# A change to a kernel

A Trainium2 kernel in raw Bass. Each change is traced through the code before it is run; then its result is given, and at the end why.

## The inputs

From the reference program:

~~~python
D_MODEL = 1024
BATCH = 1
SEQ = 2048
DEPTH = 1
DEC_BATCH = 1
DEC_SEQ = 32
PAST_LEN = 256
CHUNK = 64
N_META = 16
META_PAD = (-N_META) % CHUNK
HEAD_DIM = 64
A_HEADS = D_MODEL // 128
A_KV_HEADS = A_HEADS // 4
A_GROUP = A_HEADS // A_KV_HEADS
WINDOW = 128
WIN_CHUNKS = WINDOW // CHUNK
B_HEADS = D_MODEL // 256
SB_BLOCK = 128
C_HEADS = D_MODEL // 256
C_DK = HEAD_DIM
C_DV = HEAD_DIM
CONV_W = 4
GDN_CHUNK = 64
D_A = A_HEADS * HEAD_DIM
D_KV_A = A_KV_HEADS * HEAD_DIM
D_B = B_HEADS * HEAD_DIM
D_C = C_HEADS * C_DV
D_MIX = D_A + D_B + D_C
C_CONV = C_HEADS * (2 * C_DK + C_DV)
N_IN = D_A + 2 * D_KV_A + 3 * D_B + C_CONV + 2 * C_HEADS + D_MIX
RMS_EPS = 1e-6
NEG = -1e30
kernel_name = "hybrid_stream_swa_sb_gdn_step"
_drawn_inputs = setup_inputs
def setup_inputs(seed: int = 0) -> dict:
    key = jax.random.key(seed)
    ks = jax.random.split(key, 20)
    f32 = jnp.float32
    win_rows = min(WINDOW, PAST_LEN)
    nrm = lambda k, shape, scale: scale * jax.random.normal(k, shape, f32)
    dt = jnp.exp(jax.random.uniform(ks[15], (DEPTH, C_HEADS), f32, math.log(1e-3), math.log(1e-1)))
    return {
        'x_prompt': nrm(ks[0], (BATCH, SEQ, D_MODEL), 1.0),
        'x_sample': nrm(ks[1], (DEC_BATCH, DEC_SEQ, D_MODEL), 1.0),
        'cache_a_k': nrm(ks[2], (DEPTH, DEC_BATCH, win_rows, A_KV_HEADS, HEAD_DIM), 1.0),
        'cache_a_v': nrm(ks[3], (DEPTH, DEC_BATCH, win_rows, A_KV_HEADS, HEAD_DIM), 1.0),
        'cache_b_k': nrm(ks[4], (DEPTH, DEC_BATCH, PAST_LEN, B_HEADS, HEAD_DIM), 1.0),
        'cache_b_v': nrm(ks[5], (DEPTH, DEC_BATCH, PAST_LEN, B_HEADS, HEAD_DIM), 1.0),
        'state_c_conv': nrm(ks[6], (DEPTH, DEC_BATCH, CONV_W - 1, C_CONV), 1.0),
        'state_c_ssm': nrm(ks[7], (DEPTH, DEC_BATCH, C_HEADS, C_DK, C_DV), 0.1),
        'meta_tokens': nrm(ks[8], (N_META, D_MODEL), 1.0),
        'norm_pre': 1.0 + nrm(ks[9], (DEPTH, D_MODEL), 0.02),
        'norm_post': 1.0 + nrm(ks[10], (DEPTH, D_MODEL), 0.02),
        'w_in': nrm(ks[11], (DEPTH, D_MODEL, N_IN), D_MODEL ** -0.5),
        'w_out': nrm(ks[12], (DEPTH, D_MIX, D_MODEL), D_MIX ** -0.5),
        'sinks_a': nrm(ks[13], (DEPTH, A_HEADS), 0.5),
        'conv_c': nrm(ks[14], (DEPTH, CONV_W, C_CONV), CONV_W ** -0.5),
        'a_log_c': jnp.log(jax.random.uniform(ks[16], (DEPTH, C_HEADS), f32, 1.0, 16.0)),
        'dt_bias_c': dt + jnp.log(-jnp.expm1(-dt)),
        'onorm_c': 1.0 + nrm(ks[17], (DEPTH, C_DV), 0.02),
    }
def setup_inputs(seed=0):
    import zlib
    import numpy as np
    out = dict(_drawn_inputs(seed))
    spreads = {}
    factors = {}
    for name, (base, spread) in spreads.items():
        noise = np.random.default_rng([zlib.crc32(name.encode()), seed]).standard_normal(out[name].shape)
        drawn = base * np.exp(spread * noise) if base else spread * noise
        out[name] = __import__('jax').numpy.asarray(drawn.astype(out[name].dtype))
    for name, factor in factors.items():
        out[name] = (out[name] * factor).astype(out[name].dtype)
    return out
~~~

## The kernel

This version passes the check below. Parts that the changes do not touch are left out, as marked.

~~~python
from contextlib import ExitStack
import numpy as np
import concourse.bass as bass
from concourse import mybir
F32 = mybir.dt.float32
F32R = mybir.dt.float32r
BF16 = mybir.dt.bfloat16
ALU = mybir.AluOpType
ACT = mybir.ActivationFunctionType
AX = mybir.AxisListType
P = 128
D = 1024
KT = D // P
SEQ, NMETA, NSAMP, PAST, WIN = 2048, 16, 32, 256, 128
CH = 64
# ... lines 16 to 18 left out
SROW = ROW0 + SEQ
TILES = -(-(SROW + NSAMP) // P)
T = TILES * P
LAST = TILES - 1
SP0 = SROW - LAST * P
AH, AKV, BH, CHD = 8, 2, 4, 4
AG = AH // AKV
QA, KA, VA, QB, KB, VB, XC = 0, 512, 640, 768, 1024, 1280, 1536
AB, ZZ = 2304, 2312
VAW, VBW, ABW = 128, 256, 8
RV = VAW + VBW + ABW
SCALE = HD ** -0.5
NEG = -1e30
LN_EXP = "natural_log_exp_and_others"
BLOCKS = [(512 * b, min(512, T - 512 * b)) for b in range(-(-T // 512))]
NBLK = len(BLOCKS)
SWAPPED = 3
BT = 3
CW = BT * P
CBLOCKS = [(CW * b, min(CW, T - CW * b)) for b in range(-(-T // CW))]
NB = len(CBLOCKS)
SBLOCKS = [(max(PAD, CW * b), min(CW * (b + 1), SROW + NSAMP) - max(PAD, CW * b)) for b in range(NB)]
RAWZ = KT
LEVELS = 6
C_ID, C_TRI, C_BLK, C_LO, C_HI = 0, 128, 256, 384, 512
C_CTRI, C_CID, C_LVL = 640, 640 + CH, 640 + 2 * CH
# ... lines 45 to 51 stand in the diff
    same = r[:, None] // CH == r[None, :] // CH
    cf = np.zeros((P, NCF), np.float32)
    cf[:, C_ID:C_ID + P] = np.eye(P)
    cf[:, C_TRI:C_TRI + P] = same & (r[:, None] <= r[None, :])
    cf[:, C_BLK:C_BLK + P] = same
    cf[:, C_LO:C_LO + P] = (r < CH)[:, None]
    cf[:, C_HI:C_HI + P] = (r >= CH)[:, None]
    j, i = r[:, None] % CH, np.arange(CH)[None, :]
    cf[:, C_CTRI:C_CTRI + CH] = j <= i
    cf[:, C_CID:C_CID + CH] = j == i
    for lv in range(LEVELS):
        s = 1 << lv
        cf[:, C_LVL + lv * CH:C_LVL + (lv + 1) * CH] = (j // (2 * s) == i // (2 * s)) & (j % (2 * s) < s) & (i % (2 * s) >= s)
    cf[:, C_EPS] = 1e-6
    cf[:, C_ONE] = 1.0
    cb = np.zeros((P, NCB), np.float32)
    cb[:, M_ID:M_ID + P] = np.eye(P)
# ... lines 69 to 75 stand in the diff
    return cf, cb
def stream_layer(nc, io):
    top = ExitStack()
    with top:
        top.enter_context(nc.allow_non_contiguous_dma(reason="short vectors turned onto the partitions"))
        scope = [0]
        def fresh(name):
            scope[0] += 1
            return f"{name}_{scope[0]}"
        def sb(name, shape, dt=F32, st=top):
            return st.enter_context(nc.sbuf_tensor(fresh(name), shape, dt))
        def pb(name, shape, st):
            return st.enter_context(nc.psum_tensor(fresh(name), shape, F32))
        def sem(name, st):
            return nc.alloc_semaphore(name=fresh(name))
        cf = sb("cf", [P, NCF])
        cb = sb("cb", [P, NCB], BF16)
        base = sb("base", [P, KT // 2, T])
        base_flat = base[:, :, :].rearrange("p k t -> p (k t)")
        w_raw = base_flat[:, 0:KT * D].rearrange("p (k n) -> p k n", k=KT)
# ... lines 96 to 99 left out
        bcols = slice(VAW, VAW + VBW)
        new = slice(SP0, SP0 + NSAMP)
        mix, uT, sz, hs, cv = io["mix"], io["uT"], io["sz"], io["hs"], io["cv"]
        ident = cf[:, C_ID:C_ID + P]
        identb = cb[:, M_ID:M_ID + P]
        eps = cf[:, C_EPS:C_EPS + 1]
        one = cf[:, C_ONE:C_ONE + 1]
# ... lines 107 to 112 left out
        def rows_and_conv(cx, acc, side, begun):
# ... lines 114 to 118 left out
            AT = SROW - CBLOCKS[NB - 1][0]
            assert CBLOCKS[NB - 1][1] == AT + 2 * NSAMP
# ... lines 121 to 124 left out
            with ExitStack() as st:
# ... lines 126 to 147 left out
                ends = sb("ends", [P, NC, 3 + NSAMP], st=st)
# ... lines 149 to 158 left out
                (consts_in, taps_in, vectors_kept, vectors_turned, tails_turned, tails_copied, small_in, masks_in, cb_in, s0_in, zeroed, halo_zero, zero_ready, zero_out, w_high, w_low, sq_done, ln_done, rstd_done,
                 scaled, turned, kept, high, low, row_ready, row_kept, acc_ready, raw_kept, tapped, tap, halo_kept, copied, sample_tap, tail_kept, state_kept,
                 conv_done, sig_done, silu_done, squared, ss_ready, ss_ln, rn_done, normed, gate_v, gate_s, sums, out_done) = (
                     sem(n, st) for n in names)
                x_in = [sem(f"x_in{i}", st) for i in range(2)]
                w_raw_in = [sem(f"w_raw_in{i}", st) for i in range(2)]
                split_out = [sem(f"split_out{i}", st) for i in range(2 * BT)]
                cv_out = [sem(f"cv_out{c}", st) for c in range(NC)]
# ... lines 167 to 174 left out
                def split_weights(j):
                    if j < 2:
                        k = slice(j * KT // 2, (j + 1) * KT // 2)
                        return wv_hi[:, k], wv_lo[:, k]
                    return side.w[:, j - 2, 0], side.w[:, j - 2, 1]
                def in_block(n):
                    return (n // BT) % 2, slice(n % BT * P, n % BT * P + P)
# ... lines 182 to 189 left out
                with nc.Block() as block:
                    @block.sync
                    def _(sp):
                        def load_x(n):
# ... lines 194 to 200 left out
                            elif n == LAST:
                                sp.wait_ge(zeroed, 2)
                                sp.dma_start(xin[0:SP0, s, :], xp[SEQ - SP0:SEQ, :]).then_inc(x_in[s], 16)
                                sp.dma_start(xin[SP0:SP0 + NSAMP, s, :], io["x_sample"][0]).then_inc(x_in[s], 16)
                            else:
                                sp.dma_start(xin[:, s, :], xp[n * P - CH:(n + 1) * P - CH, :]).then_inc(x_in[s], 32)
                        def load_weights(j):
# ... lines 208 to 210 left out
                            if j < 2:
                                for c0, at, width in ((VA, 0, VAW), (VB, VAW, VBW), (AB, VAW + VBW, ABW)):
                                    sp.dma_start(to[:, :, at:at + width], w_in[:, j * KT // 2:(j + 1) * KT // 2, c0:c0 + width]).then_inc(w_raw_in[j % 2], 16)
                            else:
                                sp.dma_start(to, w_in[:, :, XC + (j - 2) * P:XC + (j - 1) * P]).then_inc(w_raw_in[j % 2], 48)
                        def store_split(n):
                            s, part = in_block(n)
                            sp.wait_ge(low, n + 1)
                            for a, h_ in enumerate((h_hi, h_lo)):
                                sp.dma_start(hs[a, :, :, n * P:(n + 1) * P].rearrange("k p t -> p k t"), h_[:, s, :, part].bitcast(F32)).then_inc(
# ... lines 221 to 228 left out
                        for c in (slice(C_ID, C_ID + P), slice(C_EPS, NCF)):
# ... lines 230 to 256 left out
                        b0 = slice(VAW, VAW + VBW)
                        stores = [(rows("p_b_v")[0:NMETA, :], vrow[PAD:CH, 0, b0]),
# ... lines 259 to 261 left out
                                  (rows("s_b_v"), vrow[SP0:SP0 + NSAMP, LAST, b0]),
                                  (rows("p_a_v")[0:WIN - SP0, :], vrow[SP0:P, LAST - 1, 0:VAW]),
                                  (rows("p_a_v")[WIN - SP0:WIN, :], vrow[0:SP0, LAST, 0:VAW]),
                                  (rows("s_a_v")[WIN - NSAMP:WIN, :], vrow[SP0:SP0 + NSAMP, LAST, 0:VAW]),
                                  (rows("s_a_v")[0:WIN - NSAMP, :], rows("cache_a_v")[NSAMP:WIN, :]),
                                  (rows("s_a_k")[0:WIN - NSAMP, :], rows("cache_a_k")[NSAMP:WIN, :])]
                        for q in range(UNITS + NC + 1):
# ... lines 269 to 283 left out
                            if q == 10:
                                sp.wait_ge(zero_ready, 1)
                                for scratch, tiles in ((uT, 9), (sz, KT)):
                                    for c0, w in ((0, PAD), (SROW + NSAMP, T - SROW - NSAMP)):
# ... lines 288 to 312 left out
                    def _(pool):
                        pool.memset(xin[0:CH, 0, :], 0.0).then_inc(zeroed, 1)
                        pool.dma_start(cb[:, :], io["cb"]).then_inc(cb_in, 16)
# ... lines 316 to 327 left out
                        for b in range(NB):
                            for c in range(NC):
                                silu(NC * b + c)
                            if b == NB - 4:
                                pool.wait_ge(silu_done, NC * (b + 1))
                                pool.wait_ge(turned, 2 * (LAST - 1))
                                pool.memset(xin[SP0 + NSAMP:P, LAST % 2, :], 0.0).then_inc(zeroed, 1)
# ... lines 335 to 337 left out
                    def _(act):
# ... lines 339 to 346 left out
                        def split_high(n):
# ... lines 348 to 352 left out
                            act.activation(h_hi[:, s, :, part], hf, ACT.Copy).then_inc(high, 1)
# ... lines 354 to 409 left out
                        def gate_sums():
# ... lines 411 to 413 left out
                            for c in range(2):
                                for par in range(2):
                                    half = slice(par * CH, par * CH + CH)
# ... lines 417 to 460 left out
                    def _(dve):
# ... lines 462 to 464 left out
                        def keep(n):
                            if n:
                                dve.wait_ge(low, n)
                            for half in range(2):
                                k = slice(half * KT // 2, (half + 1) * KT // 2)
                                dve.wait_ge(turned, 2 * n + half + 1)
                                dve.tensor_tensor(hf[:, k], tp[:, half], gpre[:, k].unsqueeze(2).to_broadcast([P, KT // 2, P]), ALU.mult).then_inc(kept, 1)
                        def split_low(n):
                            s, part = in_block(n)
                            dve.wait_ge(high, n + 1)
                            dve.tensor_tensor(h_lo[:, s, :, part], hf, h_hi[:, s, :, part].bitcast(F32), ALU.subtract).then_inc(low, 1)
# ... lines 476 to 482 left out
                        def taps_of(u):
# ... lines 484 to 492 left out
                            if b == NB - 1:
                                dve.tensor_copy(ends[:, c, :], x[:, AT:AT + 3 + NSAMP]).then_inc(copied, 1)
# ... lines 495 to 498 left out
                        def sample_rows():
                            ys = y[(NB - 1) % 2][:, :, AT:AT + NSAMP]
                            part = y[(NB - 1) % 2][:, :, AT + NSAMP:AT + 2 * NSAMP]
# ... lines 502 to 509 left out
                            dve.tensor_tensor(ys, ends[:, :, 3:3 + NSAMP], tap_of(3), ALU.mult).then_inc(sample_tap, 1)
                            dve.wait_ge(state_kept, 1)
                            for t in range(3):
                                dve.wait_ge(sample_tap, 2 * t + 1)
                                dve.tensor_tensor(part, ends[:, :, t:t + NSAMP], tap_of(t), ALU.mult).then_inc(sample_tap, 1)
                                dve.wait_ge(sample_tap, 2 * t + 2)
                                dve.tensor_tensor(ys, ys, part, ALU.add).then_inc(sample_tap, 1)
                            dve.wait_ge(sample_tap, 7)
                            dve.memset(part, 0.0).then_inc(conv_done, 1)
# ... lines 519 to 531 left out
                        def gates_second():
# ... lines 533 to 540 left out
                            dve.memset(gate_g[SP0 + NSAMP:P, LAST, :], 0.0).then_inc(gate_v, 1)
# ... lines 542 to 597 left out
                    def _(pe):
                        def turn(n):
                            pe.wait_ge(scaled, n + 1)
                            for half in range(2):
                                if n:
                                    pe.wait_ge(kept, 2 * n - 1 + half)
                                for k in range(KT // 2):
                                    at = (half * KT // 2 + k) * P
                                    last = pe.transpose(tp[:, half, k, :], xin[:, n % 2, at:at + P], ident)
                                last.then_inc(turned, 1)
                        def row(n):
                            s, part = in_block(n)
# ... lines 610 to 641 left out
                        pe.transpose(gsum[:, 0, 0:KT + 7 * NC], small[0:KT + 7 * NC, :], ident[0:KT + 7 * NC, 0:KT + 7 * NC]).then_inc(vectors_turned, 1)
# ... lines 643 to 648 left out
                        for q in range(UNITS + NC):
# ... lines 650 to 665 left out
                            if q == UNITS + 2:
                                pe.wait_ge(tail_kept, 2)
                                pe.transpose(tp[0:6 * NC, 0, 0, :], tails[:, :, :, :].rearrange("p a w c -> p (a w c)"), ident).then_inc(tails_turned, 1)
# ... lines 669 to 673 left out
        class SideProjection:
            def __init__(self, st, acc, tiles, sizes):
# ... lines 676 to 710 left out
                self.w_in_slot = [sem(f"side_w_in{i}", st) for i in range(2)]
                self.rows_in = [sem(f"side_rows_in{i}", st) for i in range(2)]
                self.w_high, self.w_low = sem("side_w_high", st), sem("side_w_low", st)
                self.acc_ready, self.staged = (sem(n, st) for n in ("side_acc_ready", "side_staged"))
                self.stored = [sem(f"side_stored{i}", st) for i in range(2)]
# ... lines 716 to 757 left out
            def load(self, sp, t):
                if t >= len(self.tiles):
                    return
                at, segs = 0, self.tiles[t][0]
                if t >= 2:
                    sp.wait_ge(self.w_low, t - 1)
                for c0, width in segs:
                    sp.dma_start(self.raw[:, t % 2, :, at:at + width], w_in[:, :, c0:c0 + width]).then_inc(self.w_in_slot[t % 2], 32 // len(segs))
# ... lines 766 to 782 left out
        def delta_net(cx, side, begun):
            with ExitStack() as st:
# ... lines 785 to 791 left out
                tg, dec, at, xt0, xc, rr, vn, oo, osq = (carve(4, CH) for _ in range(9))
# ... lines 793 to 799 left out
                prev_in, diff_done, first_zero, first_in = (sem(n, st) for n in ("prev_in", "diff_done", "first_zero", "first_in"))
# ... lines 801 to 817 left out
                (tg_ready, dec_ready, dec_done, rows_ready, v_kept, rows_kept, kq_ready, at_ready, qk_ready, level,
                 xt0_ready, x_turned, xh_kept, y_ready, y_kept, z_ready, x_new, xt_ready, ks_ready, r_ready, vn_ready, vn_kept,
                 ds_ready, state_ready, o_ready, o_sum, o_squared, o_rss, o_ln, o_rstd, o_scaled, o_normed, ot_ready, ot_kept,
                 onorm_in, out_done, o_part, tile_in, o_stored) = (sem(n, st) for n in names)
                lvl = lambda l: cf[:, C_LVL + l * CH:C_LVL + (l + 1) * CH]
                by_bank = lambda ap: ap.rearrange("p (a b) i -> p b a i", b=2)
                part = lambda b: slice(b * CH, (b + 1) * CH)
# ... lines 825 to 837 left out
                with nc.Block() as block:
# ... lines 839 to 849 left out
                    def _(pool):
# ... lines 851 to 867 left out
                        for m in range(TILES + 1):
                            if m < TILES:
                                pool.wait_ge(at_ready, 4 * m + 4)
                                for l in range(LEVELS):
# ... lines 872 to 875 left out
                                    pool.tensor_tensor(atl[:, l], at[:, :, :], wide(lvl(l), 4), ALU.mult).then_inc(level, 1)
# ... lines 877 to 901 left out
                    def _(pe):
# ... lines 903 to 954 left out
                        def read_state(c):
# ... lines 956 to 962 left out
                            for h in range(4):
                                half = slice((h % 2) * CH, (h % 2) * CH + CH)
# ... lines 965 to 969 left out
                        def new_values(c):
# ... lines 971 to 977 left out
                            half = slice(at0, at0 + CH)
# ... lines 979 to 981 left out
                        def update_state(c):
                            m, at0 = c // 2, (c % 2) * CH
                            half = slice(at0, at0 + CH)
                            pe.wait_ge(vn_kept, c + 1)
                            for h in range(4):
                                o = (h // 2) * HD
                                last = pe.matmul(b_ds[(h % 2) * CH:(h % 2) * CH + CH, o:o + HD], kd[half, m % 2, h], vn[half, h],
                                                 start=True, stop=True)
                            last.then_inc(ds_ready, 1)
                        def outputs(c):
                            m, half = c // 2, part(c % 2)
                            pe.wait_ge(vn_kept, c + 1)
                            for h in range(4):
                                last = pe.matmul(b_vn[half, 1, h], qk[half, m % 2, h], vn[half, h], start=True, stop=True)
                            last.then_inc(o_ready, 1)
                        def outputs_transposed(m):
                            pe.wait_ge(o_normed, m + 1)
                            for a in range(2):
                                last = pe.transpose(b_ot[:, a * P:(a + 1) * P],
                                                    oo[:, 2 * a:2 * a + 2, :].rearrange("p h v -> p (h v)"), ident)
# ... lines 1002 to 1042 left out
                    def _(act):
# ... lines 1044 to 1059 left out
                        def previous_rows():
                            for to in (slice(1, 113), slice(113, P)):
# ... lines 1062 to 1103 left out
                    def _(dve):
                        flat = lambda ap: ap.rearrange("p h i -> p (h i)")
                        def products(m):
# ... lines 1107 to 1110 left out
                            for h in range(4):
                                dve.scalar_tensor_tensor(out=at[:, h, :], in0=b_kq[:, h % 2, h // 2, 1], scalar=cx["beta"][:, m, h:h + 1],
                                                         in1=dec[:, h, :], op0=ALU.mult, op1=ALU.mult).then_inc(at_ready, 1)
                            if m >= 2:
                                dve.wait_ge(o_ready, 2 * (m - 1))
# ... lines 1116 to 1146 left out
                        def residual(c):
                            m, at0 = c // 2, (c % 2) * CH
                            half = slice(at0, at0 + CH)
# ... lines 1150 to 1153 left out
                            for h in range(4):
                                o = 2 * HD + (h // 2) * HD
                                dve.scalar_tensor_tensor(out=rr[half, h], in0=b_s[half, h % 2, o:o + HD], scalar=cx["neg_eg"][half, m, h:h + 1],
                                                         in1=vr[half, m % 2, h], op0=ALU.mult, op1=ALU.add).then_inc(r_ready, 1)
                        def values(c):
                            m, at0 = c // 2, (c % 2) * CH
                            half = slice(at0, at0 + CH)
                            dve.wait_ge(vn_ready, c + 1)
                            if c >= 2:
                                dve.wait_ge(o_ready, c - 1)
                            dve.tensor_tensor(vn[half], b_vn[half, 0], cx["beta"][half, m, :].unsqueeze(2).to_broadcast([CH, 4, HD]),
# ... lines 1165 to 1171 left out
                        def finish(m):
                            dve.wait_ge(o_ready, 2 * m + 2)
# ... lines 1174 to 1224 left out
        def a_key_stores(m):
            pk = io["p_a_k"][0, 0].rearrange("t h d -> t (h d)")
            sk = io["s_a_k"][0, 0].rearrange("t h d -> t (h d)")
            if m == LAST - 1:
                return [(pk[0:WIN - SP0, :], slice(SP0, P))]
            return [(pk[WIN - SP0:WIN, :], slice(0, SP0)), (sk[WIN - NSAMP:WIN, :], slice(SP0, SP0 + NSAMP))]
        def b_key_stores(m):
            pk = io["p_b_k"][0, 0].rearrange("t h d -> t (h d)")
            sk = io["s_b_k"][0, 0].rearrange("t h d -> t (h d)")
            if m == 0:
                return [(pk[0:P - PAD, :], slice(PAD, P))]
            if m == LAST:
                return [(pk[m * P - PAD:m * P - PAD + SP0, :], slice(0, SP0)), (sk, slice(SP0, SP0 + NSAMP))]
            return [(pk[m * P - PAD:(m + 1) * P - PAD, :], slice(0, P))]
        def window_attention():
            with ExitStack() as st:
                kc = sb("kc", [P, P], st=st)
                vc = sb("vc", [P, P], st=st)
                kcT = sb("kcT", [P, P], st=st)
                nsink, psink = (sb(n, [P, 2, AG], st=st) for n in ("nsink", "psink"))
                krow = sb("krow", [P, 2, P], st=st)
                pr = sb("pr", [P, 4, AG, 2 * P], st=st)
                pt = sb("pt", [P, 2, 2, AG, P], st=st)
                mx, nm, den, se, rd = (sb(n, [P, 4, AG], st=st) for n in ("mx", "nm", "den", "se", "rd"))
                b_sc = pb("b_sc", [P, 2, AG, 2 * P], st)
                b_pt = pb("b_pt", [P, 2, AG, P], st)
                b_o = pb("b_o", [P, 2, AG, P], st)
                names = ("cache_in turned kct_kept nsink_ready scores_ready max_ready bias_ready exp_done sink_biased sink_exp "
                         "den_ready recip_ready normed pt_ready pt_kept_act pt_kept_dve o_ready o_kept "
                         "swapped krow_turned krow_kept krow_out").split()
                (cache_in, turned, kct_kept, nsink_ready, scores_ready, max_ready, bias_ready, exp_done, sink_biased, sink_exp,
                 den_ready, recip_ready, normed, pt_ready, pt_kept_act, pt_kept_dve, o_ready, o_kept,
                 swapped, krow_turned, krow_kept, krow_out) = (sem(n, st) for n in names)
                spilled = [sem(f"spilled{b}", st) for b in range(NBLK)]
                PIECES = [1, 2, 4, 8, 12, TILES]
                u_in = [sem(f"u_in{i}", st) for i in range(len(PIECES) - 1)]
# ... lines 1261 to 1269 stand in the diff
                    d = slice(j * HD, (j + 1) * HD)
                    if m == 0:
                        return [(vA[:, 0, d], slice(0, P), 0)]
                    if m == TILES:
                        new = slice(SP0, SP0 + NSAMP)
                        return [(vc[:, d], slice(0, P), 0), (vA[new, LAST, d], new, WIN)]
                    return [(vA[:, m - 1, d], slice(0, P), 0), (vA[:, m, d], slice(0, P), P)]
                with nc.Block() as block:
                    @block.sync
                    def _(sp):
                        def load_piece(i):
                            rows = slice(PIECES[i] * P if i else 0, PIECES[i + 1] * P)
                            sp.dma_start(reg[:, 0:5, rows], uT[0:5, :, rows].rearrange("k p t -> p k t")).then_inc(u_in[i], 16)
                        load_piece(0)
                        sp.dma_start(kc[:, :], io["cache_a_k"][0, 0].rearrange("t h d -> t (h d)")).then_inc(cache_in, 16)
                        sp.dma_start(vc[:, :], io["cache_a_v"][0, 0].rearrange("t h d -> t (h d)")).then_inc(cache_in, 16)
                        for i in range(1, len(PIECES) - 1):
                            load_piece(i)
                        for b in range(SWAPPED):
                            c0, w = BLOCKS[b]
                            sp.wait_ge(o_kept, 4 * b + 5)
                            sp.dma_start(mix[0:4, :, c0:c0 + w].rearrange("k p t -> p k t"), reg[:, 0:4, c0:c0 + w]).then_inc(spilled[b], 16)
                            sp.dma_start(reg[:, 4:6, c0:c0 + w], uT[7:9, :, c0:c0 + w].rearrange("k p t -> p k t")).then_inc(swapped, 16)
                            sp.wait_ge(spilled[b], 16)
                            sp.dma_start(reg[:, 0:2, c0:c0 + w], uT[5:7, :, c0:c0 + w].rearrange("k p t -> p k t")).then_inc(swapped, 16)
                        sp.wait_ge(swapped, 32 * SWAPPED)
                        sp.wait_ge(krow_kept, 1)
                        for n, m in enumerate((LAST - 1, LAST)):
                            for dst, part in a_key_stores(m):
                                sp.dma_start(dst, krow[part, n, :]).then_inc(krow_out, 16)
                        sp.wait_ge(krow_out, 48)
                    @block.tensor
                    def _(pe):
                        def scores(n):
                            m, s = units[n]
                            R, K = rows_of(m), keys(m)
                            if n >= 2:
                                pe.wait_ge(exp_done, AG * (n - 1))
                            if s == 0 and m in PIECES[:-1]:
# ... lines 1309 to 1317 stand in the diff
                                rows = u_first if m == 0 else reg
                                qh, at = rows[half[j], 2 * s + u, q0:q0 + R], 2 * j + u
                                if m < TILES:
                                    k0 = max(m - 1, 0) * P
                                    last = pe.matmul(b_sc[0:R, n % 2, at, 0:K], qh, rows[half[j], 4, k0:k0 + K], start=False, stop=True,
                                                     skip_group_check=True)
                                else:
                                    pe.matmul(b_sc[0:R, n % 2, at, 0:WIN], qh, kcT[half[j], :], start=True, stop=True)
                                    last = pe.matmul(b_sc[0:R, n % 2, at, WIN:K], qh, reg[half[j], 4, SROW:SROW + NSAMP], start=True, stop=True)
                            last.then_inc(scores_ready, 1)
                        def turn(n):
                            m, s = units[n]
                            R = rows_of(m)
                            pe.wait_ge(normed, n + 1)
# ... lines 1332 to 1337 stand in the diff
                                    last = pe.transpose(b_pt[0:kn, t, g, 0:R], pr[0:R, n % 4, g, k0:k0 + kn], ident[0:R, 0:R])
                            last.then_inc(pt_ready, 1)
                        def values(n):
                            m, s = units[n]
                            R = rows_of(m)
                            pe.wait_ge(pt_kept_act, n + 1)
# ... lines 1344 to 1349 stand in the diff
                                    v, part, _ = heads[j][t]
                                    last = pe.matmul(b_o[j * CH:(j + 1) * CH, m % 2, 2 * s:2 * s + 2, 0:R], v, pt[part, n % 2, t, 2 * j:2 * j + 2, 0:R],
                                                     start=(t == 0), stop=(t == len(heads[0]) - 1))
                            last.then_inc(o_ready, 1)
                        for n in range(N + 4):
                            if n < N:
                                scores(n)
                            if n == 2:
                                pe.wait_ge(cache_in, 32)
                                pe.transpose(b_pt[:, 0, 0, :], kc[:, :], ident).then_inc(turned, 1)
                            if n == 3:
                                pe.wait_ge(kct_kept, 1)
                            if 3 <= n < N + 3:
                                turn(n - 3)
                            if n >= 4:
                                values(n - 4)
                        for n, m in enumerate((LAST - 1, LAST)):
                            last = pe.transpose(b_pt[:, 0, n, :], reg[:, 4, m * P:(m + 1) * P], ident)
                        last.then_inc(krow_turned, 1)
                    @block.scalar
                    def _(act):
                        def exps(n):
                            m, s = units[n]
                            R, K = rows_of(m), keys(m)
                            act.wait_ge(bias_ready, n + 1)
                            if n >= 4:
                                act.wait_ge(pt_ready, n - 3)
                            for g in range(AG):
                                act.activation(pr[0:R, n % 4, g, 0:K], b_sc[0:R, n % 2, g, 0:K], ACT.Exp, bias=nm[0:R, n % 4, g:g + 1],
# ... lines 1379 to 1381 left out
                        def keep(n):
                            m, s = units[n]
                            R = rows_of(m)
                            act.wait_ge(pt_ready, n + 1)
                            if n >= 2:
                                act.wait_ge(o_ready, n - 1)
                            act.activation(pt[:, n % 2, 0, :, 0:R], b_pt[:, 0, :, 0:R], ACT.Copy).then_inc(pt_kept_act, 1)
# ... lines 1389 to 1394 left out
                    def _(pool):
                        for n, (m, s) in enumerate(units):
                            R, K = rows_of(m), keys(m)
                            pool.wait_ge(exp_done, AG * (n + 1))
                            pool.wait_ge(recip_ready, n + 1)
                            x = pr[0:R, n % 4, :, 0:K]
                            pool.tensor_tensor(x, x, rd[0:R, n % 4, :].unsqueeze(2).to_broadcast([R, AG, K]), ALU.mult).then_inc(normed, 1)
                    @block.vector
                    def _(dve):
                        for s in range(2):
                            pairs = lambda ap: ap.rearrange("p (j g) -> p j g", j=AKV)
# ... lines 1406 to 1409 left out
                        def bias(n):
                            m, s = units[n]
                            R, K = rows_of(m), keys(m)
                            dve.wait_ge(scores_ready, n + 1)
                            dve.tensor_reduce(mx[0:R, n % 4, :], b_sc[0:R, n % 2, :, 0:K], AX.X, ALU.max).then_inc(max_ready, 1)
                            dve.wait_ge(max_ready, n + 1)
                            if n >= 4:
                                dve.wait_ge(exp_done, AG * (n - 3))
# ... lines 1418 to 1421 left out
                        def norm(n):
                            m, s = units[n]
                            R, K = rows_of(m), keys(m)
                            dve.wait_ge(sink_exp, n + 1)
                            dve.wait_ge(exp_done, AG * (n + 1))
# ... lines 1427 to 1431 left out
                        def keep(n):
                            m, s = units[n]
                            R = rows_of(m)
                            dve.wait_ge(pt_ready, n + 1)
                            if n >= 2:
                                dve.wait_ge(o_ready, n - 1)
                            part = key_tiles(m, 0)[-1][1]
                            if m == 0:
                                dve.memset(pt[:, n % 2, 1, :, :], 0.0).then_inc(pt_kept_dve, 1)
                            else:
                                dve.tensor_copy(pt[part, n % 2, 1, :, 0:R], b_pt[0:part.stop - part.start, 1, :, 0:R]).then_inc(pt_kept_dve, 1)
                        def keep_out(m):
                            dve.wait_ge(o_ready, 2 * m + 2)
                            q0, cnt = (SROW, NSAMP) if m == TILES else (m * P, SP0 if m == LAST else P)
                            dve.tensor_copy(reg[:, 0:AG, q0:q0 + cnt], b_o[:, m % 2, :, 0:cnt]).then_inc(o_kept, 1)
                        for n in range(N + 5):
# ... lines 1448 to 1453 left out
                            if n == 2:
                                dve.wait_ge(turned, 1)
                                dve.tensor_copy(kcT[:, :], b_pt[:, 0, 0, :]).then_inc(kct_kept, 1)
# ... lines 1457 to 1459 left out
                        dve.tensor_copy(krow[:, :, :], b_pt[:, 0, 0:2, :]).then_inc(krow_kept, 1)
        def stick_breaking():
# ... lines 1462 to 1466 left out
            with ExitStack() as st:
# ... lines 1468 to 1479 left out
                b_o = pb("b_o", [P, 2, 512], st)
                krow = sb("krow", [P, 2, 2 * VBW], st=st)
                spilled = [sem(f"spilled{b}", st) for b in range(NBLK)]
                qk_in = [sem(f"qk_in{b}", st) for b in range(NBLK)]
                names = ("cache_in turned kct_kept z_ready keep_ready one_ready prod_ready wt_ready wt_kept "
                         "o_ready o_kept part_kept o_stored wo_in vend_ready vend_kept first_zero vc_done ends_zero ends_in").split()
                (cache_in, turned, kct_kept, z_ready, keep_ready, one_ready, prod_ready, wt_ready, wt_kept,
                 o_ready, o_kept, part_kept, o_stored, wo_in, vend_ready, vend_kept, first_zero, vc_done, ends_zero, ends_in) = (sem(n, st) for n in names)
                steps = []
                for m in range(TILES + 1):
                    for a in range(2):
                        if m == TILES:
                            steps.append((m, a, 0, PAST + NSAMP, True, True))
                            continue
                        L = (m + 1) * P
                        for k0 in range((L - 1) // KC * KC, -1, -KC):
                            steps.append((m, a, k0, min(KC, L - k0), k0 + KC >= L, k0 == 0))
# ... lines 1497 to 1515 left out
                krow_turned, krow_kept, krow_out = sem("krow_turned", st), sem("krow_kept", st), [sem(f"krow_out{i}", st) for i in range(2)]
# ... lines 1517 to 1525 left out
                def rows_of(m):
                    return NSAMP if m == TILES else P
                def key_tiles(s, hh):
                    m, a, k0, nk = steps[s][:4]
                    h = 2 * a + hh
                    d = slice(VAW + h * HD, VAW + (h + 1) * HD)
                    if m == TILES:
                        dc = slice(h * HD, (h + 1) * HD)
                        return [(vc[:, 0, dc], slice(0, P), 0), (vc[:, 1, dc], slice(0, P), P), (dnew[new, dc], new, PAST)]
                    return [(vrow[:, k0 // P + t, d], slice(0, P), t * P) for t in range(nk // P)]
                def keep_weights(eng, s, hh, copy):
                    eng.wait_ge(wt_ready, 2 * s + hh + 1)
                    if s >= 4 and hh == 0:
                        eng.wait_ge(o_ready, s - 3)
                    R = rows_of(steps[s][0])
# ... lines 1541 to 1545 left out
                    else:
                        first.then_inc(part_kept, 1)
                        copy(wt[new, s % 4, hh, len(full), 0:R], b_w[0:NSAMP, hh, len(full), 0:R]).then_inc(wt_kept, 1)
                with nc.Block() as block:
                    @block.sync
                    def _(sp):
# ... lines 1552 to 1556 left out
                        sp.dma_start(vends[TILES:TILES + 1, :], sample[NSAMP - 1:NSAMP, :]).then_inc(ends_in, 16)
# ... lines 1558 to 1561 left out
                        sp.dma_start(dnew[SP0 + 1:SP0 + NSAMP, :], sample[0:NSAMP - 1, :]).then_inc(cache_in, 16)
                        for b in range(SWAPPED, NBLK):
                            c0, w = BLOCKS[b]
                            sp.dma_start(mix[0:4, :, c0:c0 + w].rearrange("k p t -> p k t"), reg[:, 0:4, c0:c0 + w]).then_inc(spilled[b], 16)
                            sp.dma_start(reg[:, KS:KS + 2, c0:c0 + w], uT[7:9, :, c0:c0 + w].rearrange("k p t -> p k t")).then_inc(qk_in[b], 16)
                            sp.wait_ge(spilled[b], 16)
                            sp.dma_start(reg[:, QS:QS + 2, c0:c0 + w], uT[5:7, :, c0:c0 + w].rearrange("k p t -> p k t")).then_inc(qk_in[b], 16)
                        wo = io["w_out"][0]
                        pieces = [(w_raw[j * CH:(j + 1) * CH, g, :], wo[(j * AG + g) * HD:(j * AG + g + 1) * HD, :])
                                  for g in range(AG) for j in range(AKV)]
                        pieces += [(w_raw[:, k, :], wo[k * P:(k + 1) * P, :]) for k in range(AG, KT)]
                        for g in range(GROUPS):
                            sp.wait_ge(krow_kept, g + 1)
                            for m in key_group(g):
                                for dst, part in b_key_stores(m):
                                    sp.dma_start(dst, krow[part, g % 2, (m % 2) * VBW:(m % 2 + 1) * VBW]).then_inc(krow_out[g % 2], 16)
# ... lines 1578 to 1583 left out
                    def _(pe):
                        def scores(s):
                            m, a, k0, nk, first, last_ = steps[s]
                            R = rows_of(m)
# ... lines 1588 to 1591 left out
                            q0 = SROW if m == TILES else m * P
                            masks = [(nk - P, M_B)] if first else []
                            if m == TILES:
                                masks = [(PAST, M_B)]
                                for hh in range(2):
                                    half = slice(hh * CH, hh * CH + CH)
                                    pe.matmul(b_z[0:R, s % 2, hh, 0:PAST], reg[half, QS + a, q0:q0 + R], kcT[half, a, :], start=True, stop=True)
                                for hh in range(2):
                                    half = slice(hh * CH, hh * CH + CH)
                                    last = pe.matmul(b_z[0:R, s % 2, hh, PAST:nk], reg[half, QS + a, q0:q0 + R], reg[half, KS + a, SROW:SROW + NSAMP],
                                                     start=True, stop=False, skip_group_check=True)
                            else:
                                for hh in range(2):
                                    half = slice(hh * CH, hh * CH + CH)
                                    last = pe.matmul(b_z[0:R, s % 2, hh, 0:nk], reg[half, QS + a, q0:q0 + R], reg[half, KS + a, k0:k0 + nk],
# ... lines 1607 to 1629 left out
                        def values(s):
                            m, a, k0, nk, first, last_ = steps[s]
                            R = rows_of(m)
# ... lines 1633 to 1638 left out
                            for t in range(len(heads[0])):
                                for hh in range(2):
                                    v, part, at = heads[hh][t]
                                    last = pe.matmul(b_o[hh * CH:hh * CH + CH, rowno[s] % 2, 0:R], v, wt[part, s % 4, hh, t, 0:R],
                                                     start=(first and t == 0), stop=(last_ and t == len(heads[0]) - 1))
                            last.then_inc(o_ready, 1)
                        def turn_keys(g):
                            for m in key_group(g):
                                for a in range(2):
                                    at = (m % 2) * VBW + a * P
# ... lines 1649 to 1682 left out
                    def _(act):
                        def sigmoids(s):
                            m, a, k0, nk, first, last_ = steps[s]
                            R = rows_of(m)
# ... lines 1687 to 1713 left out
                    def _(pool):
                        def store_outputs(b, tiles_done):
                            c0, w = BLOCKS[b]
                            pool.wait_ge(o_kept, 2 * tiles_done)
                            pool.dma_start(mix[4:6, :, c0:c0 + w].rearrange("k p t -> p k t"), reg[:, QS:QS + 2, c0:c0 + w]).then_inc(o_stored, 16)
# ... lines 1719 to 1726 left out
                    def _(dve):
                        def open_row(s):
                            m, a, k0, nk, first, last_ = steps[s]
# ... lines 1730 to 1738 left out
                        def scan(s, hh):
                            m, a, k0, nk, first, last_ = steps[s]
# ... lines 1741 to 1744 left out
                        def keep_out(row):
                            m, a = row // 2, row % 2
                            q0, cnt = (SROW, NSAMP) if m == TILES else (m * P, SP0 if m == LAST else P)
                            dve.tensor_scalar(reg[:, QS + a, q0:q0 + cnt], b_o[:, row % 2, 0:cnt], vend[:, a, m:m + 1], None, ALU.add).then_inc(o_kept, 1)
                        for s in range(N + VALUE + 1):
# ... lines 1750 to 1756 left out
                            if s >= VALUE + 1 and steps[s - VALUE - 1][5]:
                                dve.wait_ge(o_ready, s - VALUE)
# ... lines 1759 to 1763 left out
        def output():
            with ExitStack() as st:
# ... lines 1766 to 1773 left out
                mix_in, x_in, y_out = ([sem(f"{n}{i}", st) for i in range(3)] for n in ("mix_in", "x_in", "y_out"))
                names = "gpost_in w_hi w_lo z_sig z_gated gated m_hi m_lo y_ready sq_done ln_done rstd_done normed summed".split()
                (gpost_in, w_hi, w_lo, z_sig, z_gated, gated, m_hi, m_lo, y_ready, sq_done, ln_done, rstd_done, normed,
                 summed) = (sem(n, st) for n in names)
# ... lines 1778 to 1799 left out
                with nc.Block() as block:
                    @block.sync
                    def _(sp):
                        def load(n, s, q):
# ... lines 1804 to 1810 left out
                            elif exact(n) and n == LAST:
                                sp.dma_start(xres[0:SP0, s, :], xp[SEQ - SP0:SEQ, :]).then_inc(x_in[s], 16)
                                sp.dma_start(xres[SP0:SP0 + NSAMP, s, :], io["x_sample"][0]).then_inc(x_in[s], 16)
# ... lines 1814 to 1899 left out
                    def _(pool):
# ... lines 1901 to 1903 left out
                        def result(n, s, q):
                            part = slice(CH, P) if exact(n) and n == 0 else slice(0, SP0 + NSAMP if exact(n) and n == LAST else P)
# ... lines 1906 to 1909 left out
                            pool.tensor_tensor(yy[part, s], yy[part, s], xres[part, s, :], ALU.add).then_inc(summed, 1)
# ... lines 1911 to 1913 left out
                            elif exact(n) and n == LAST:
                                pool.dma_start(yp[SEQ - SP0:SEQ, :], yy[0:SP0, s]).then_inc(y_out[s], 16)
                                pool.dma_start(io["y_sample"][0], yy[SP0:SP0 + NSAMP, s]).then_inc(y_out[s], 16)
# ... lines 1917 to 1932 left out
        cx["S"] = sb("cx_S", [P, 2, 2, HD], st=mixers)
# ... lines 1934 to 1943 left out
        reg = sb("reg", [P, 6, T], st=mixers)
# ... lines 1945 to 1963 left out
    for name, tiles in (("mix", KT), ("uT", 9), ("sz", KT), ("cv", 6)):
# ... lines 1965 to 1976 left out
~~~

## The check

Each version is built for the chip and then run in the instruction-level simulator with its race detector on. The run must end, and the outputs must be finite and agree with the reference within bounds. A version can fail by a data race, a semaphore race, a deadlock, NaN or inf, wrong values, a read of memory that it has not written, or a refusal by the build. The simulator fills memory that was never written with NaN and refuses most reads of bytes that still belong to an earlier tile.

## Change 1, to the kernel above

~~~diff
--- before.py
+++ after.py
@@ -45,7 +45,7 @@
 C_EPS = C_LVL + LEVELS * CH
 C_ONE = C_EPS + 1
 NCF = C_EPS + 2
-M_ID, M_DT, M_A0, M_A1, M_A, M_B = 0, 128, 192, 320, 576, 832
+M_ID, M_DT, M_A0, M_A1, M_B = 0, 128, 192, 320, 576
 NCB = M_B + 128
 def shape_constants():
     r = np.arange(P)
@@ -69,7 +69,6 @@
     cb[:, M_DT:M_DT + CH] = np.where(j <= i, 0, NEG)
     q, k = r[:, None], np.arange(2 * P)[None, :]
     win = np.where(q < CH, k < 3 * CH, k >= CH)
-    cb[:, M_A:M_A + 2 * P] = np.where(win, 0, NEG)
     cb[:, M_A1:M_A1 + 2 * P] = np.where(win & (k >= PAD), 0, NEG)
     cb[:, M_A0:M_A0 + P] = np.where(win[:, P:] & (k[:, :P] >= PAD), 0, NEG)
     cb[:, M_B:M_B + P] = np.where(r[None, :] < r[:, None], 0, NEG)
@@ -1261,9 +1260,15 @@
                 vA = vrow
                 units = [(m, s) for m in range(TILES + 1) for s in range(AG // 2)]
                 slots = [(j, u) for u in range(2) for j in range(AKV)]
+                BAND = 3 * CH
+                halves = [slice(c * CH, (c + 1) * CH) for c in range(2)]
+                b_band = b_pt[:, :, :, :].rearrange("p c g k -> p c (g k)").rearrange("p c (t g k) -> p c t g k", t=2, g=AG)
+                p_band = pt[:, :, :, :, :].rearrange("p n c g k -> p n c (g k)").rearrange("p n c (t g k) -> p n c t g k", t=2, g=AG)
                 N = len(units)
                 def keys(m):
-                    return P if m == 0 else (WIN + NSAMP if m == TILES else 2 * P)
+                    return P if m == 0 else (WIN + NSAMP if m == TILES else (2 * P if m == 1 else BAND))
+                def banded(m):
+                    return 2 <= m < TILES
                 def rows_of(m):
                     return NSAMP if m == TILES else P
                 def key_tiles(m, j):
@@ -1309,9 +1314,18 @@
                                 pe.wait_ge(u_in[PIECES.index(m)], 16)
                             half = [slice(j * CH, (j + 1) * CH) for j in range(AKV)]
                             q0 = SROW if m == TILES else m * P
+                            if banded(m):
+                                for u in range(2):
+                                    for c in range(2):
+                                        for j in range(AKV):
+                                            k0 = (m - 1) * P + c * CH
+                                            last = pe.matmul(b_sc[halves[c], n % 2, 2 * j + u, 0:BAND], reg[half[j], 2 * s + u, q0 + c * CH:q0 + (c + 1) * CH],
+                                                             reg[half[j], 4, k0:k0 + BAND], start=True, stop=True)
+                                last.then_inc(scores_ready, 1)
+                                return
                             for a in range(0, AG, 2):
                                 if m < TILES:
-                                    at = M_A0 if m == 0 else (M_A1 if m == 1 else M_A)
+                                    at = M_A0 if m == 0 else M_A1
                                     pe.matmul(b_sc[:, n % 2, a:a + 2, 0:K], identb, wide(cb[:, at:at + K], 2), start=True, stop=False,
                                               skip_group_check=True)
                             for j, u in slots:
@@ -1332,6 +1346,17 @@
                             if n:
                                 pe.wait_ge(pt_kept_act, n)
                                 pe.wait_ge(pt_kept_dve, n)
+                            if banded(m):
+                                for g in range(AG):
+                                    for c in range(2):
+                                        pe.transpose(b_band[:, c, 0, g, :], pr[halves[c], n % 4, g, c * CH:c * CH + P], ident[halves[c], halves[c]])
+                                for g in range(AG):
+                                    for c in range(2):
+                                        k0 = 0 if c else P
+                                        last = pe.matmul(b_band[halves[c], c, 1, g, :], pr[halves[c], n % 4, g, k0:k0 + CH], ident[halves[c], halves[c]],
+                                                         start=True, stop=True)
+                                last.then_inc(pt_ready, 1)
+                                return
                             for t, (_, part, k0) in enumerate(key_tiles(m, 0)):
                                 kn = part.stop - part.start
                                 for g in range(AG):
@@ -1344,6 +1369,14 @@
                             pe.wait_ge(pt_kept_dve, n + 1)
                             if n >= 4 and s == 0:
                                 pe.wait_ge(o_kept, n // 2 - 1)
+                            if banded(m):
+                                for c, t in ((0, 1), (0, 0), (1, 0), (1, 1)):
+                                    for j in range(AKV):
+                                        tile_, part = (m - 1 + (c + t) % 2, halves[c] if t else slice(0, P))
+                                        last = pe.matmul(b_o[halves[j], m % 2, 2 * s:2 * s + 2, halves[c]], vA[part, tile_, halves[j]],
+                                                         p_band[part, n % 2, c, t, 2 * j:2 * j + 2, :], start=(c != t), stop=(c == t))
+                                last.then_inc(o_ready, 1)
+                                return
                             heads = [key_tiles(m, j) for j in range(AKV)]
                             for t in range(len(heads[0])):
                                 for j in range(AKV):
~~~

### Trace

1. The diff in order.
 - Constants: `M_A` goes, `M_B` moves from 832 to 576, `NCB` becomes 704, and the `M_A` mask write goes.
 - `window_attention` setup: new `BAND` = 192, `halves`, the views `b_band` over `b_pt` and `p_band` over `pt`, a new `keys(m)`, and `banded(m)`.
 - `scores`: a branch for m = 2..16 writes `b_sc` without a mask, and the mask choice for the other tiles becomes `M_A0` or `M_A1`.
 - `turn`: a branch writes `b_pt` through `b_band`.
 - `values`: a branch reads `p_band` and `vA` and writes `b_o`.

2. Sizes. PAD = 48 and SROW = 64 + 2048 = 2112 (consistent with `xp[n * P - CH:...]`). 2144/128 rounds up to 17 tiles, so T = 2176, LAST = 16, SP0 = 64. `units` holds 18·2 = 36 entries, and n = 2m+s.

3. Constants. `M_A0` spans 192..319, `M_A1` 320..575 and `M_B` 576..703. They are disjoint and end at 704 = `NCB`. Does a remaining path need `M_A`? The masked branch now runs only for m = 0 and 1, and `masks = [(nk - P, M_B)]` uses the name. The DRAM declaration and the load of `cb` are left out. No printed line names `M_A`.

4. Is dropping the mask exact? The old mask for m ≥ 2 was `np.where(q < CH, k < 3 * CH, k >= CH)`. Queries 0..63 saw keys 0..191 of the tile pair, and queries 64..127 saw keys 64..255. The new `k0 = (m - 1) * P + c * CH` with width 192 gives exactly these. For m = 2, c = 0 the keys are columns 128..319, past the padding at 0..47. For m = 16, c = 1 they are 1984..2175, ending exactly at T. Those last queries are sample and padding rows, which `keep_out` discards with cnt = SP0 = 64.

5. Scores PSUM. `b_sc` is [P,2,4,256] fp32, 4 banks. Slot n%2 has two banks; at = 2j+u puts j=0 in the first and j=1 in the second. Could two row tiles meet in one bank? The contraction rows are `half[j]`, so row tile j always writes bank j. Output partitions `halves[c]` are column tiles, which may share a bank. Every matmul has start and stop, so a `first_mm` clearing bits over the bank harms no open sum. Input m=2 is covered by the wait on `u_in[1]` (columns 256..511), which sits above the branch; m=3 lies in the same piece. The wait `exp_done` ≥ 4(n-1) also sits above it, so the slot's old data has been consumed. N = 192 fits one bank.

6. Consumers of scores. The reduce, exps and pool multiply all use K = `keys(m)` = 192 over R = 128 rows. Both halves have columns 0..191 written: n=4 as well as n=33. No unwritten or stale score column is read. In `pr`, column x of half c now means key x + 64c of the pair.

7. Turn indexing. `b_pt` is [P,2,4,128]: bank c, and `b_band` splits its 512 columns into t·256 + g·64 + k.
 - c=0,t=0: `pr` columns 0..127, pair keys 0..127, tile m-1.
 - c=1,t=0: columns 64..191, pair keys 128..255, tile m.
 - c=0,t=1: k0 = 128, columns 128..191, keys 128..191, tile m rows 0..63, output partitions 0..63.
 - c=1,t=1: k0 = 0, columns 0..63, keys 64..127, tile m-1 rows 64..127, output partitions 64..127.
 `ident[halves[c], halves[c]]` is a 64×64 identity on the same partitions as the operand. Shapes are [64,128] to [128,64] and [64,64] to [64,64]. The second kind is an ordinary matmul with an identity, so it computes the same transpose.

8. Bank hazards of turn. Row tile c writes only bank c, for both transposes and matmuls, so different row tiles never share a bank within the unit. The waits `pt_kept_act` ≥ n and `pt_kept_dve` ≥ n precede the branch, so no reader is in either bank. The increment is on the last matmul; the Trainium skill's page "TensorE: Matmul & The Clock Gate" states that matmuls complete in program order, so `pt_ready` covers all sixteen.

9. Do the keeps read PSUM that was never written? ACT copies all 128 partitions and 512 columns of bank 0; DVE does the same for bank 1, since `key_tiles(m,0)[-1][1]` is 0..127. The t=1 part of bank 0 has partitions 64..127 unwritten by this unit, and bank 1 has partitions 0..63 so. Before the first banded unit (n=4), m=1 (n=2,3) transposed tiles t=0 and t=1 in full: every partition and column of both banks. The leftovers are old finite probabilities in the same tensor. Bits cleared by `first_mm` leave data readable, as the skill's page "PSUM — Partial Sum Buffer" says. These leftovers land in `pt`, and step 10 checks that nothing multiplies them.

10. Values. The order is (c,t) = (0,1),(0,0),(1,0),(1,1).
 - (0,1): tile m, partitions 0..63, start.
 - (0,0): tile m-1, all partitions, stop.
 - (1,0): tile m, all, start.
 - (1,1): tile m-1, partitions 64..127, stop.
 These match step 7, and the leftover halves are outside `part`. `p_band[..., 2*j:2*j+2, :]` is [.,2,64], equal to output `b_o[halves[j], m%2, 2s:2s+2, halves[c]]`. `vA[part, tile_, halves[j]]` gives the columns of kv head j, as `d` did.

11. Accumulation bits. `b_o` has one bank per m%2. Start for c=1 clears the bank's bits in the quadrants of j, but the c=0 sum is already closed, and s=0 is closed before s=1. Each j has its own quadrants. (0,0) finds the bits set by (0,1) at the same columns and adds; (1,1) likewise. Each sum is correct.

12. Do different row tiles write the `b_o` bank together? Rows 0..63 run first, then two full 128-row sets, then rows 64..127. The two half tiles are separated by full-array matmuls, which need both row groups. Between values(n) and values(n+1) lie scores and a turn that use both row groups, with in-order completion. No adjacent pair of different half tiles meets in that bank.

13. Reuse of buffers. `values` keeps its waits on both keep semaphores and on `o_kept`. For `pt` slot n%2, both keeps wait for `o_ready` ≥ n-1, still one increment per unit. `pr` slot n%4 is rewritten after `pt_ready` ≥ n-3. The swap of block 0 waits for `o_kept` ≥ 5, hence after m=4 last read tile 3 keys; m=5 starts at column 512. Early returns skip no increment, since each branch makes its one.

14. Legality. All operands of TensorE in the new branches are fp32 on partitions starting at 0 or 64, outputs lie in PSUM within one bank, and the views are contiguous splits of existing tensors. No space is added.

15. Forecast. The riskiest access is the full copy of banks with a part not written by the unit; the m=1 transposes close it for initialisation, and `part` in `values` keeps it out of sums. The row-tile order in `b_o` is the second, closed by the order of the four pairs. No fault was found, so a pass is expected, with the left-out uses of `cb` as the residual doubt.

Verdict before the run: it passes the check (chance of passing: 88 in 100).

### Result

The version failed with a data race.

~~~text
PsumBankConflict: PSUM bank conflict (core 0): PE WRITE(b_o_179) and the earlier PE WRITE(b_o_179) both use PSUM bank 6, partitions 0-31, and nothing orders them: the earlier instruction is PE instruction #6502 and engine PE is only synchronized with PE instructions through #6473. PSUM collision: two Tensor Engine matmuls from different row tiles (stationary operands at SBUF partitions 0 and 64, tiling mode 64x64) write the same PSUM bank quadrant (partitions 0-63 and 0-63) without ordering. The PE array runs different row tiles of one tiling mode concurrently; on trn2 this is NRT error 1004 (PSUM_COLLISION) at 4 or more fp32 columns per matmul and silently wrong sums at 1-2 columns.
Prior Instruction I-12428 :  PE Matmult wait:S[o_kept_197]>=1 out=[dt.float32@b_o_179_set:[[1024, 64], [128, 2], [1, 64]]] in=[dt.float32@pt_171_set+256:[[2048, 64], [1, 128]], dt.float32@vrow_4_set+784:[[6664, 64], [1, 64]]] start_tensor_calc=True stop_tensor_calc=False tile_size=(64, 64) tile_position=(0, 0) 
Current Instruction I-12434 :  PE Matmult out=[dt.float32@b_o_179_set+64:[[1024, 64], [128, 2], [1, 64]]] in=[dt.float32@pt_171_set+131840:[[2048, 64], [1, 128]], dt.float32@vrow_4_set+426888:[[6664, 64], [1, 64]]] start_tensor_calc=False stop_tensor_calc=True tile_size=(64, 64) tile_position=(64, 0) 
~~~

## Trying a fix

The message names two writes of `b_o` in bank 6 from row tiles 0 and 64, both in 64x64 mode. They are the new `values` pairs (0,1) and (1,1) of n=4, as `o_kept` >= 1 shows: `part = halves[c] if t` cuts the contraction to partitions 0..63, then 64..127. Step 12 counted on the full-array matmuls between them, but queue order alone does not order row tiles. The same slip joins (1,1) of s=0 to (0,1) of s=1 in that bank. The repair has to order both pairs or use no row tiles. Contracting all 128 partitions cures both without a semaphore, provided the unused half of each `p_band` t=1 block is zero. A zero block of `ident` can write that once into `b_pt`; in `turn` and banded `scores` each row tile keeps its own bank.

~~~diff
--- before.py
+++ after.py
@@ -1354,4 +1354,7 @@
                                     for c in range(2):
                                         k0 = 0 if c else P
+                                        if n == 4:
+                                            pe.matmul(b_band[halves[1 - c], c, 1, g, :], pr[halves[c], n % 4, g, k0:k0 + CH], ident[halves[c], halves[1 - c]],
+                                                      start=True, stop=True)
                                         last = pe.matmul(b_band[halves[c], c, 1, g, :], pr[halves[c], n % 4, g, k0:k0 + CH], ident[halves[c], halves[c]],
                                                          start=True, stop=True)
@@ -1373,5 +1376,5 @@
                                 for c, t in ((0, 1), (0, 0), (1, 0), (1, 1)):
                                     for j in range(AKV):
-                                        tile_, part = (m - 1 + (c + t) % 2, halves[c] if t else slice(0, P))
+                                        tile_, part = m - 1 + (c + t) % 2, slice(0, P)
                                         last = pe.matmul(b_o[halves[j], m % 2, 2 * s:2 * s + 2, halves[c]], vA[part, tile_, halves[j]],
                                                          p_band[part, n % 2, c, t, 2 * j:2 * j + 2, :], start=(c != t), stop=(c == t))
~~~

Every banded matmul into `b_o` now spans all 128 rows, so no two row tiles meet there. At n=4 the zeros fill the unused t=1 halves; row tile c still writes only bank c, and later banded units leave those halves alone, so both keeps copy zeros. `vA` rows were already contracted in full before the change. No semaphore count or space changes. The remaining risk is a fault hidden behind this race. Chance of passing: 88 in 100.

The patched version passed the check.

The pass confirms that the race on `b_o` is gone and that the added zeros leave the outputs right; the patched version was not run on a chip. The patch cures the fault. It gives up the 64-row contraction of the t=1 blocks and adds eight matmuls at n=4. "has to order both pairs or use no row tiles" is too narrow: a bank for each row tile would also do. The s=0 to s=1 pair was not tested alone.

## Why change 1 failed

The deciding rule is the message's and that of the Trainium skill's page "PSUM — Partial Sum Buffer": different row tiles may not access one PSUM bank at the same time, and software must synchronize them. Before the change, `b_o` matmuls for m < `TILES` contracted all 128 partitions.

Whether a chip would be harmed is unclear: the hazard is real on trn2, but four full-row matmuls separate this pair.

The trace in hindsight. Step 12 went wrong. It asked the right question, found the exact order of row tiles, then closed it with "separated by full-array matmuls, which need both row groups", and judged only adjacent pairs. Nothing in the code or the quoted rule makes an intervening matmul of another shape a barrier, and the branch has no `wait_ge` between (0,1) and (1,1).

The same step's use of the scores and the turn between `values(n)` and `values(n+1)` as a separation is unsupported in the same way. For n=32 it is also false: no scores are left to issue, and `turn(34)`, the turn between, reads only `pr` rows 0..31. Among the writes of that bank, (1,1) of s=0 and (0,1) of s=1 are adjacent, so the step's last sentence is false too. `values(n+1)` waits for the keeps of `turn(n+1)`, which the loop issues before `values(n)`. Those waits therefore do not cover the last (1,1) matmuls of `values(n)`, which share the bank when s goes from 0 to 1.

Step 3 is wrong that the load of `cb` is left out: `pool.dma_start(cb[:, :], io["cb"])` is printed. The slip has no part in the failure.

Step 15 repeated the closure as "closed by the order of the four pairs". Steps 5 and 8 were sound on the banks: scores give row tile j its own bank, and turns give row tile c its own. The patched version keeps both.

To carry over. When matmuls are split to contract over half the partitions, list every writer of each PSUM bank and quadrant by its row tile, and require a completion wait or an explicit drain between different row tiles of one tiling mode or a bank for each, or contract over all the partitions with zeros in the unused half. Do not accept issue order or full-row matmuls in between as that wait or drain.
